# A change to a kernel

A Trainium2 kernel in raw Bass. Each change is traced through the code before it is run; then its result is given, and at the end why.

## The inputs

From the reference program:

~~~python
D_MODEL = 1024
BATCH = 1
SEQ = 512
DEPTH = 2
BRANCH_WIDTH = 512
N_BRANCHES = 3
SWA_Q_HEADS = 8
SWA_KV_HEADS = 2
SWA_GROUP = SWA_Q_HEADS // SWA_KV_HEADS
SWA_HEAD_DIM = BRANCH_WIDTH // SWA_Q_HEADS
WINDOW = 128
N_BUCKETS = 32
MAX_DISTANCE = 128
CONV_CHANNELS = BRANCH_WIDTH
CONV_WIDTH = 31
MLA_HEADS = 8
MLA_Q_RANK = 256
MLA_KV_RANK = 128
MLA_NOPE_DIM = 64
MLA_ROPE_DIM = 32
MLA_V_DIM = BRANCH_WIDTH // MLA_HEADS
ROPE_THETA = 10000.0
Q_BLOCK = 128
D_FF = 4 * D_MODEL
EPS = 1e-6
NEG_INF = -1e30
IN_SPLIT_SIZES = (
    SWA_Q_HEADS * SWA_HEAD_DIM,
    SWA_KV_HEADS * SWA_HEAD_DIM,
    SWA_KV_HEADS * SWA_HEAD_DIM,
    2 * CONV_CHANNELS,
    MLA_Q_RANK,
    MLA_KV_RANK,
    MLA_ROPE_DIM,
    N_BRANCHES * D_MODEL,
)
IN_COLS = sum(IN_SPLIT_SIZES)
IN_SPLIT_POINTS = tuple(sum(IN_SPLIT_SIZES[: i + 1]) for i in range(len(IN_SPLIT_SIZES) - 1))
GRID_W = 64
CTX_LEN = 256
F32 = jnp.float32
A_HEADS = 4
A_QK_DIM = 64
A_V_DIM = 2 * A_QK_DIM
def setup_inputs(seed=0):
    out = dict(first_inputs(seed))
    for name, value in second_inputs(seed + 1).items():
        if name != "x":
            out[name + "_2"] = value
    return out
def setup_inputs(seed=0):
    import zlib
    import numpy as np
    out = dict(_drawn_inputs(seed))
    spreads = {}
    factors = {'swa_sinks': 8.0,
     'g_q_norm': 8.0,
     'g_kv_norm': 5.289,
     'b_dw': 2.92,
     'b_conv_ln': 5.789,
     'l0_norm1_2': 4.492,
     'l0_lam_q1_2': 5.845,
     'l0_lam_k1_2': 3.059,
     'l0_lam_q2_2': 8.0,
     'l0_lam_k2_2': 8.0,
     'l0_subln_2': 5.529,
     'l0_w2_f_2': 8.0,
     'l0_w2_b_2': 8.0,
     'l0_a0_2': 8.0,
     'l0_lnx_w_2': 8.0,
     'l0_lnx_b_2': 30.43,
     'l1_norm1_2': 2.926,
     'l1_norm2_2': 3.063,
     'l1_conv_b_2': 28.349,
     'l1_a_log_f_2': 3.648,
     'l1_d_skip_2': 64.0,
     'l1_ssm_norm_2': 25.604,
     'l1_gk_b_f_2': 8.0,
     'l1_gk_b_b_2': 8.0,
     'l1_gla_norm_2': 8.0,
     'l0_norm2_2': 4.138}
    for name, (base, spread) in spreads.items():
        noise = np.random.default_rng([zlib.crc32(name.encode()), seed]).standard_normal(out[name].shape)
        drawn = base * np.exp(spread * noise) if base else spread * noise
        out[name] = __import__('jax').numpy.asarray(drawn.astype(out[name].dtype))
    for name, factor in factors.items():
        out[name] = (out[name] * factor).astype(out[name].dtype)
    return out
~~~

## The kernel

This version passes the check below. Parts that the changes do not touch are left out, as marked.

~~~python
import math
from contextlib import ExitStack
import numpy as np
import concourse.bass as bass
from concourse import mybir
F32 = mybir.dt.float32
F32R = mybir.dt.float32r
I32 = mybir.dt.int32
ALU = mybir.AluOpType
ACT = mybir.ActivationFunctionType
AX = mybir.AxisListType.X
P = 128
BANK = 512
D_MODEL, SEQ, CTX, DEPTH, D_FF = 1024, 512, 256, 2, 4096
# ... lines 15 to 19 left out
    parts, at, col = [], {}, 0
# ... lines 21 to 23 left out
        full = np.zeros((P, a.shape[1]), np.float32)
        full[:a.shape[0]] = a
        parts.append(full)
        at[name] = (col, a.shape[1])
# ... lines 28 to 35 left out
    spread, fold = np.zeros((P, P)), np.zeros((P, P))
# ... lines 37 to 108 left out
        for cm, _ in self.closing:
# ... lines 110 to 113 left out
        self.eng, self.done, self.n = eng, done, 0
# ... lines 115 to 121 left out
        self.ps = ctx.enter_context(nc.psum_tensor("banks", [P, 8, BANK], F32))
        part = [2, KD, P]
# ... lines 124 to 129 left out
        at = -(-self.nc.sbuf_base // 32) * 32
        whole = ctx.enter_context(self.nc.sbuf_tensor(name, shape, F32))
        views = []
        for part, dims in parts:
# ... lines 134 to 136 left out
    def const(self, name, rows=slice(0, P)):
        at, width = CONST_AT[name]
        return self.consts[rows, at:at + width]
# ... lines 140 to 143 left out
        self.kit, self.sources = kit, (first, second)
        self.landed, self.held = zip(*(kit.ph.held_sem(f"{name}_landed{s}") for s in range(2)))
    def __call__(self, sp):
        part = 2 * KD * P
        raw = self.kit.ring[:, 2 * part:4 * part].rearrange("p (s k n) -> p s k n", s=2, k=KD)
# ... lines 149 to 152 left out
class Split:
    def __init__(self, kit, name, tokens, in_place=None, low_place=None, fetch=None):
        self.fetch = fetch
        self.kit, self.name, self.tokens, self.in_place, self.x_lo = kit, name, tokens, in_place, low_place
        self.ctx = ExitStack()
    def __enter__(self):
        kit, nc, name, sem = self.kit, self.kit.nc, self.name, self.kit.ph.sem
        part = 2 * KD * P
        self.w_hi, self.w_lo = kit.w_hi, kit.w_lo
        self.raw = kit.ring[:, 2 * part:4 * part].rearrange("p (s k n) -> p s k n", s=2, k=KD)
        self.x_hi = self.in_place
        if self.in_place is None:
            self.x_hi = self.ctx.enter_context(nc.sbuf_tensor(f"{name}_x_hi", [P, KD, self.tokens], F32R))
        if self.x_lo is None:
            self.x_lo = self.ctx.enter_context(nc.sbuf_tensor(f"{name}_x_lo", [P, KD, self.tokens], F32R))
# ... lines 168 to 190 left out
    def round_x(self, act, x):
# ... lines 192 to 195 left out
        for k in range(KD + 1):
            if k < KD:
                act.activation(self.x_lo[:, k, :], x[:, k, :], ACT.Copy).then_inc(self.x_rounded, 1)
            if k > 0:
                act.wait_ge(self.x_cut, k)
                act.activation(self.x_hi[:, k - 1, :], x[:, k - 1, :], ACT.Copy).then_inc(self.x_ready, 1)
    def rest_of_x(self, dve, x):
        hi, done = (self.x_hi, self.x_ready) if self.in_place is None else (self.x_lo, self.x_cut)
# ... lines 204 to 207 left out
    def multiply(self, pe, i, t, x, banks, spans, per_turn=4, arriving=None):
        pe.wait_ge(self.w_ready, i * per_turn + (t + 1))
        x_hi, x_lo = x
        hi, lo = self.w_hi[:, t % 2], self.w_lo[:, t % 2]
        for k in range(KD):
# ... lines 213 to 232 stand in the diff
        with ph as block:
            @block.sync
            def _(sp):
                if split.fetch is None:
                    split.load(sp, 0, weights[:, :, 0:256])
                    split.load(sp, 1, weights[:, :, 256:512])
                def turn(i, pairs):
                    for s in range(pairs):
# ... lines 241 to 249 stand in the diff
                    following(sp)
            @block.tensor
            def _(pe):
                def turn(i, first, count=4):
                    for t in range(count):
# ... lines 255 to 271 stand in the diff
                split.round_x(act, rhs)
                split.round_weights(act, 0, 1)
                def turn(i, count, more):
                    for t in range(count):
                        if t < more:
                            act.wait_ge(summed, i * 4 + (t + 1))
# ... lines 278 to 285 stand in the diff
                split.rest_of_weights(dve, 0, 0)
                split.rest_of_x(dve, rhs)
                split.rest_of_weights(dve, 0, 1)
                def turn(i, count, more):
                    for t in range(count):
                        if t < more:
                            split.rest_of_weights(dve, i, t + 2)
                        if engine == "vector":
                            evacuation(dve, i, t)
# ... lines 295 to 302 stand in the diff
    ph, ps = kit.ph, kit.ps
    spans = spans_of(tokens)
    squares = out if squares is None else squares
# ... lines 306 to 308 left out
    squared, totalled, summed, stepped, rooted, spread, scaled, ended = (
# ... lines 310 to 393 left out
def attention(kit, name, units, p_buf, pt_buf, small, beside=()):
    ph, ps = kit.ph, kit.ps
    n = len(units)
    scored, stepped, maxed, exped, turned, copied, mixed, emitted = (
        ph.sem(f"{name}_{s}") for s in
        ("scored", "stepped", "maxed", "exped", "turned", "copied", "mixed", "emitted"))
# ... lines 400 to 405 left out
    exps = []
# ... lines 407 to 413 left out
    def col(u, k):
        c = (u % 4) * 8 + k
        return small[:, c:c + 1]
# ... lines 417 to 425 left out
            def turn(u):
                pe.wait_ge(exped, exps[u])
                for g in of_unit[u]:
                    _, first, count = groups[g]
                    if g >= 2:
                        pe.wait_ge(copied, g - 1)
                    for k in range(count):
                        c = (first + k) * P
                        mm = pe.transpose(ps[:, 4 + g % 2, k * P:(k + 1) * P],
                                          p_buf[:, u % 2, c:c + P], kit.const("ident"))
                    mm.then_inc(turned, 1)
# ... lines 437 to 463 left out
                dve.tensor_scalar(col(u, 1), col(u, 0), -unit["scale"], None, ALU.mult).then_inc(maxed, 1)
# ... lines 465 to 507 left out
def to_channels(kit, name, y_tok, blocks, out, gain=None, place=None, early=None):
    ph, ps = kit.ph, kit.ps
    turned, taken = ph.sem(f"{name}_turned"), ph.sem(f"{name}_taken")
# ... lines 511 to 548 left out
    nc, ph, ps = kit.nc, kit.ph, kit.ps
# ... lines 550 to 559 left out
        step, spread = sb("bias_step", [P, 8]), sb("bias_spread", [P, P])
# ... lines 561 to 563 left out
        angle, turns, sig = sb("angle", [P, SEQ]), sb("turns", [P, SEQ]), sb("c_sigmoid", [P, 16])
        small_in, consts_in, pos_in, pack_in, x_in, blank, filled = (
            ph.sem(f"open_{s}") for s in ("small", "consts", "pos", "pack", "x", "blank", "filled"))
        stepped, spread_out, cut, compared, made, taken, reduced, bent, rope_done, zeroed = (
            ph.sem(f"open_{s}") for s in ("stepped", "spread", "cut", "compared", "made", "taken", "reduced", "bent",
                                          "rope", "zeroed"))
# ... lines 570 to 671 left out
        self.w_in, self.x, self.staged, self.logits, self.ckv, self.kpe = w_in, x, staged, logits, ckv, kpe
# ... lines 673 to 678 left out
        self.rounded, self.ready, self.summed, self.emptied = (
            sem(n) for n in ("rounded", "ready", "summed", "emptied"))
        part = 2 * KD * P
        self.w_hi, self.w_lo = kit.w_hi, kit.w_lo
        self.raw = kit.ring[:, 2 * part:3 * part].rearrange("p (s k n) -> p s k n", s=2, k=KD)
        self.banks = [kit.ps[:, 5 + n, :] for n in range(2)]
# ... lines 685 to 687 left out
        at = AT_CKV + n * P if n < 2 else AT_GATES + (n - 2) * P
# ... lines 689 to 712 left out
    def multiply(self, pe, halves):
        for half in halves:
            n, k0 = half // 2, half % 2 * 4
            if k0 == 0:
                pe.wait_ge(self.ready, n + 1)
                if n >= 2:
                    pe.wait_ge(self.emptied, n - 1)
            hi, lo = self.w_hi[:, n % 2], self.w_lo[:, n % 2]
            x_hi, x_lo = self.x
            for k in range(k0, k0 + 4):
                for m, (w, x) in enumerate(((hi, x_hi), (hi, x_lo), (lo, x_hi))):
                    mm = pe.matmul(self.banks[n % 2], w[:, k, :], x[:, k, :], start=(k == 0 and m == 0),
                                   stop=(k == KD - 1 and m == 2))
            if k0:
                mm.then_inc(self.summed, 1)
    def evacuate(self, act, n):
        act.wait_ge(self.summed, n + 1)
        rows, out = slice(0, P), self.staged[:, n % 3, :]
        if n == 0:
            out = self.ckv
        elif n == 1:
            rows, out = slice(0, 32), self.kpe[0:32, :]
        elif n >= 5:
            act.wait_ge(self.stored[n % 3], 16 * ((n - 2) // 3))
        act.activation(out, self.banks[n % 2][rows, :], ACT.Copy).then_inc(self.emptied, 1)
# ... lines 738 to 753 left out
        self.done, self.held = kit.ph.held_sem("conv_tapped")
# ... lines 755 to 768 left out
def grouped_attention(kit, name, groups, gates, plan, taps, taps_per_group, y, opening=None, beside=None,
                      closing=None):
    ph, ps = kit.ph, kit.ps
# ... lines 772 to 776 left out
    scored, adjusted, stepped, maxed, exped, turned, copied, mixed, emitted, y_turned, y_taken = (
        ph.sem(f"{name}_{s}") for s in ("scored", "adjusted", "stepped", "maxed", "exped", "turned", "copied",
                                        "mixed", "emitted", "y_turned", "y_taken"))
    def col(u, k, m):
        at = u % 2 * 24 + 4 * k
        return small[:, at:at + m]
# ... lines 783 to 887 left out
                        dve.tensor_scalar(col(u, 1, m), col(u, 0, m), -g["scale"], None, ALU.mult).then_inc(maxed, 1)
# ... lines 889 to 912 left out
        self.kit, self.gates, self.load_bias, self.kpe, self.cos_sin = kit, gates, load_bias, kpe, cos_sin
        self.keys, self.gated = keys, gated
        self.spread, self.timed, self.folded, self.placed = (
            kit.ph.sem(f"kpe_{s}") for s in ("spread", "timed", "folded", "placed"))
# ... lines 917 to 944 left out
    nc, ph, ps = kit.nc, kit.ph, kit.ps
# ... lines 946 to 948 left out
    padded, turned, valued, swapped, bent, gated = (
        ph.sem(f"window_{s}") for s in ("padded", "v_turned", "valued", "swapped", "bent", "gated"))
# ... lines 951 to 1031 left out
    nc, ph, ps = kit.nc, kit.ph, kit.ps
# ... lines 1033 to 1036 left out
        averaged, summed, centred, squared, totalled, stepped, rooted, spread, normed, bent = (
            ph.sem(f"conv_{s}") for s in ("averaged", "summed", "centred", "squared", "totalled", "stepped",
                                          "rooted", "spread", "normed", "bent"))
# ... lines 1040 to 1094 left out
    nc, ph, ps = kit.nc, kit.ph, kit.ps
# ... lines 1096 to 1100 left out
    q_landed, kv_landed, negated, squared, totalled, summed, stepped, rooted, spread, normed, made, taken, timed = (
        ph.sem(f"lat_{s}") for s in ("q_landed", "kv_landed", "negated", "squared", "totalled", "summed", "stepped",
                                     "rooted", "spread", "normed", "made", "taken", "timed"))
# ... lines 1104 to 1225 left out
    ps = kit.ps
# ... lines 1227 to 1231 left out
        for first in range(0, MLA_HEADS, m):
# ... lines 1233 to 1251 left out
        self.raw = kit.ring[:, 2048:4096].rearrange("p (s k n) -> p s k n", s=2, k=4)
# ... lines 1253 to 1266 left out
    nc, ph, ps = kit.nc, kit.ph, kit.ps
    w_hi, w_lo = (nc.alloc_sbuf_tensor_at(f"merge_w{n}", [P, 2, 4, P], F32R, offset=kit.ring_at + n * 4096)
                  for n in range(2))
    w_rounded, w_ready, x_rounded, x_cut, x_ready, summed, bent, timed, added = (ph.sem(f"merge_{s}") for s in (
        "w_rounded", "w_ready", "x_rounded", "x_cut", "x_ready", "summed", "bent", "timed", "added"))
# ... lines 1272 to 1468 left out
    def banks(t):
        b = t % room * len(spans)
        return [ps[:, b + s, 0:w] for s, (_, w) in enumerate(spans)]
# ... lines 1472 to 1594 left out
    def value(self, turn, name):
        return turn * len(self.names) + (self.names.index(name) + 2)
    def before(self, turn):
        return turn * len(self.names) + 1
def over(column_block, n):
    return column_block.unsqueeze(1).broadcast_to([P, n, column_block.shape[-1]])
def along(columns, n):
    return columns.unsqueeze(2).broadcast_to([columns.shape[0], columns.shape[1], n])
# ... lines 1603 to 1615 left out
    def multiply(self, pe, q, i):
        n = 3 * q + i
        pe.wait_ge(self.landed[n % 2], 16 * (n // 2 + 1))
        for k in range(2):
            for j in range(4):
                mm = pe.matmul(self.kit.ps[32 * j:32 * j + 32, 4 + i, :], self.cvec[:, 2 * q + k, :],
                               self.chunks[:, n % 2, k, j * 512:(j + 1) * 512],
                               start=(q == 0 and k == 0), stop=(q == 3 and k == 1))
        mm.then_inc(self.used, 1)
# ... lines 1625 to 1795 left out
    def col(name, c):
        at = PACK2_AT[name] + c
        return pack2(slice(at, at + 1))
# ... lines 1799 to 1934 left out
        def turn(i, part, leading=True, trailing=True, before=None):
            started = part * chunks[0]
            for k in range(len(order)):
                if leading and order[k][0] == engine:
                    step(dirs[0], i, part, i + started, order[k][1])
                at = k - lag
                if at < 0 and before is not False and order[at][0] == engine:
                    j, p = before or (i - 1, part)
                    step(dirs[1], j, p, j + p * chunks[0], order[at][1])
                if at >= 0 and trailing and order[at][0] == engine:
                    step(dirs[1], i, part, i + started, order[at][1])
# ... lines 1946 to 1955 left out
    def banks(t, k, n=4, at=0):
        flat = ps[:, t.bank + k:t.bank + k + 2, :].rearrange("p b n -> p (b n)") if at + n > 8 else ps[:, t.bank + k, :]
        return flat[:, at * 64:(at + n) * 64].rearrange("p (q n) -> p q n", n=64)
    def offset(t, part, i):
        n, at = (CTX // 64, 0) if part == 0 else (SEQ // 64, CTX + 1)
        return i * 64 + at if t.fwd else i * -64 + (at + 64 * (n - 1))
# ... lines 1962 to 2020 left out
            def step(t, turn, at, part, name):
                wait = lambda s, n: act.wait_ge(s.done, s.value(turn, n))
                if name == "grown":
                    act.wait_ge(t.dve.done, t.dve.before(turn))
                    act.wait_ge(t.pe.done, t.pe.before(turn))
                    act.activation(t.own, t.cum[:, :, bass.ds(at, 64)], ACT.Exp)
                    ins = act.activation(t.grow, t.cum[:, :, bass.ds(at, 64)], ACT.Exp, scale=-1.0)
                elif name == "identity":
                    ins = act.activation(t.zx, over(kit.const("stack"), 8), ACT.Copy)
                elif name == "v_copied":
                    ins = act.activation(t.v_chunk, f[:, RW_V:RW_V + 4, bass.ds(at + 1, 64)], ACT.Copy)
                elif name == "tm":
                    wait(t.pe, "turned")
                    act.activation(t.k_b_tok, banks(t, 1, 8), ACT.Copy)
                    ins = act.activation(t.v_tok, banks(t, 2), ACT.Copy)
                elif name[:2] == "yl":
                    wait(t.pe, f"y{name[2:]}")
                    ins = act.activation(t.yl, banks(t, 0), ACT.Copy)
                elif name == "u":
                    wait(t.pe, "u")
                    ins = act.activation(t.u, banks(t, 2), ACT.Copy)
                elif name == "y":
                    wait(t.pe, "out")
                    ins = act.activation(t.y(at, part), banks(t, 0), ACT.Copy)
                ins.then_inc(t.act.done, 1)
# ... lines 2046 to 2102 left out
    def col(name, c):
        at = PACK2_AT[name] + c
        return pack2(slice(at, at + 1))
# ... lines 2106 to 2219 left out
SSM_Z, SSM_X, SSM_B, SSM_C = 0, 4, 8, 10
SSM_COLS, AT_DT, AT_GLA, AT_GD = 1536, 1536, 1552, 3088
def ssm_branch(kit, h, pack2, w_in, y, gd, fetch, following):
# ... lines 2223 to 2225 left out
    def col(name, c):
        at = PACK2_AT[name] + c
        return pack2(slice(at, at + 1))
# ... lines 2229 to 2231 left out
    with ExitStack() as ctx:
        def sb(name, shape):
            return ctx.enter_context(nc.sbuf_tensor(name, shape, F32))
# ... lines 2235 to 2237 left out
        with nc.sbuf_tensor("ssm_raw", [P, 12, WS + 4], F32) as raw:
            flat = raw[:, :, :].rearrange("p k n -> p (k n)")
# ... lines 2240 to 2253 stand in the diff
            act_steps = ph.sem("ssm_act_steps")
            with ph as block:
                @block.sync
                def _(sp):
                    sp.dma_start(w_small[:, :, 0:16], w_in[:, :, AT_DT:AT_GLA]).then_inc(loaded, 16)
                    sp.dma_start(w_small[:, :, 16:32], w_in[:, :, AT_GD:AT_GD + 16]).then_inc(loaded, 16)
# ... lines 2260 to 2279 left out
                def _(dve):
# ... lines 2281 to 2285 left out
                    chain(dve.scalar_tensor_tensor(out=dt[:, :, :], in0=sums, scalar=0.0, in1=dt[:, :, :],
                                                   op0=ALU.max, op1=ALU.add))
# ... lines 2288 to 2305 stand in the diff
                                          ALU.mult)
                @block.scalar
                def _(act):
# ... lines 2309 to 2316 left out
                        act.activation(gd[0:16, t0:t0 + w], ps[0:16, 1 + n, 0:w], ACT.Copy)
                    for c in range(8):
# ... lines 2319 to 2325 stand in the diff
        y_tok = sb("ssm_y", [P, SEQ // P, 512])
        state = sb("ssm_state", [P, 2, 512])
        la = sb("ssm_log_decay", [P, chunks, 16])
        work = ExitStack()
        with work:
            def wb(name, shape):
                return work.enter_context(nc.sbuf_tensor(name, shape, F32))
            la_wide = wb("la_wide", [P, 2, 8, P])
            lmat = wb("lmat", [P, 2, 8, P])
            b_tok = wb("b_tok", [P, 2, P])
            cb = wb("cb", [P, 2, 2, P])
            xdt, xw = wb("xdt", [P, 2, 512]), wb("xw", [P, 2, 512])
            cum, grown, end_decay, w_end = (wb(n, [P, 2, 8]) for n in ("ssm_cum", "ssm_grown", "ssm_ends", "ssm_w"))
            inter = wb("inter", [P, 2, 512])
            sl, dd, aa, mm_done = (ph.sem(f"ssd_{s}") for s in ("rated", "dve", "act", "pe"))
            n_ctx = CTX // P
# ... lines 2342 to 2344 left out
            with ph as block:
                steps = [(i, d) for i in range(chunks) for d in range(2)]
                PE_N, DVE_N, ACT_N = 3, 6, 3
                @block.tensor
                def _(pe):
                    for u, (i, d) in enumerate(steps):
                        c = order[d][i]
                        at = column(c)
                        mask = kit.const("j_le_i" if d == 0 else "j_ge_i")
                        latent = c >= n_ctx
                        if u >= 1:
                            pe.wait_ge(dd, 1 + DVE_N * u)
                            pe.wait_ge(aa, 1 + ACT_N * u)
# ... lines 2358 to 2371 stand in the diff
                        pe.wait_ge(dd, 1 + DVE_N * u + 5)
                        if latent:
                            for hd in range(8):
# ... lines 2375 to 2384 left out
                def _(act):
                    act.activation(end_decay[:, 0, :], kit.const("ones")[:, 0:8], ACT.Copy).then_inc(aa, 1)
                    for u, (i, d) in enumerate(steps):
                        c = order[d][i]
                        act.wait_ge(mm_done, PE_N * u + 1)
# ... lines 2390 to 2397 stand in the diff
                @block.vector
                def _(dve):
# ... lines 2400 to 2402 left out
                    dve.memset(state[:, :, :], 0.0).then_inc(dd, 1)
                    for u, (i, d) in enumerate(steps):
                        c = order[d][i]
                        latent = c >= n_ctx
# ... lines 2407 to 2437 stand in the diff
                            t = inter[:, d, :]
# ... lines 2439 to 2447 left out
                        dve.tensor_tensor(state[:, d, :], state[:, d, :], ps[:, 7, :], ALU.add).then_inc(dd, 1)
# ... lines 2449 to 2453 left out
        gated = ph.sem("ssm_y_gated")
# ... lines 2455 to 2467 left out
GLA_Q, GLA_K, GLA_V, GLA_G = 0, 2, 4, 8
CLIP = 80.0
def gla_branch(kit, h, gd, pack2, w_in, gk_up, y, fetch, following):
# ... lines 2471 to 2475 left out
    with ExitStack() as ctx:
        def sb(name, shape):
            return ctx.enter_context(nc.sbuf_tensor(name, shape, F32))
        proj = sb("gla_proj", [P, 12, T2])
# ... lines 2480 to 2488 stand in the diff
        up = ring[0:16, 0:512].rearrange("p (d n) -> p d n", d=2)
# ... lines 2490 to 2568 left out
        def offset(t, part, i):
            n, at = (CTX // 64, 0) if part == 0 else (SEQ // 64, CTX)
            return i * 64 + at if t.fwd else i * -64 + (at + 64 * (n - 1))
        def bank(t, k):
            return ps[:, t.bank + k, 0:256].rearrange("p (q n) -> p q n", q=2)
        parts = ((0, CTX // 64), (1, SEQ // 64))
        with ph as block:
            @block.tensor
            def _(pe):
                def step(t, turn, i, part, name):
                    m = t.big
                    if name == "att":
                        if part == 1:
                            pe.wait_ge(t.y_taken, i + 1)
                        pe.wait_ge(t.act.done, t.act.before(turn))
                        pe.wait_ge(t.dve.done, t.dve.value(turn, "bd"))
                        for q in range(2):
# ... lines 2586 to 2591 stand in the diff
                        for q in range(4):
                            mm = pe.transpose(ps[0:64, t.bank + 2, q * P:(q + 1) * P], t.v_chunk[:, q, :],
                                              kit.const("ident"))
                    else:
                        pe.wait_ge(t.act.done, t.act.value(turn, "tok"))
                        pe.wait_ge(t.dve.done, t.dve.value(turn, "masked"))
# ... lines 2598 to 2600 left out
                        if part == 1:
                            for q in range(2):
                                pe.matmul(bank(t, 0)[:, q, :], t.v_tok[:, q, :], m["att"][:, q, :],
# ... lines 2604 to 2617 stand in the diff
            def _(act):
                def step(t, turn, at, part, name):
                    m = t.big
                    if name == "whole":
                        act.wait_ge(t.pe.done, t.pe.before(turn))
                        act.wait_ge(t.dve.done, t.dve.before(turn))
                        ins = act.activation(t.exps[:, 2], t.cum[:, :, bass.ds(at, 64)], ACT.Exp)
                    elif name == "v_copied":
# ... lines 2626 to 2633 stand in the diff
                        act.activation(m["ke_tm"], bank(t, 1), ACT.Copy)
                        pairs = ps[0:64, t.bank + 2, :].rearrange("p (q e n) -> p q e n", q=2, e=2)
                        for e, half in enumerate(HALVES):
                            ins = act.activation(t.v_tok[half, :, :], pairs[:, :, e, :], ACT.Copy)
                    else:
                        act.wait_ge(t.pe.done, t.pe.value(turn, "out"))
                        out = outs[dirs.index(t)][:, :, bass.ds(at - CTX, 64)]
                        act.activation(out, ps[:, t.bank, 0:256].rearrange("p (q n) -> p q n", q=4),
                                       ACT.Copy).then_inc(t.y_taken, 1)
                        return
                    ins.then_inc(t.act.done, 1)
                for t in dirs:
                    act.activation(t.exps[:, 0], kit.const("ones").rearrange("p (q n) -> p q n", q=2),
                                   ACT.Copy).then_inc(t.act.done, 1)
                    act.activation(t.first, kit.const("ones")[:, 0:1], ACT.Copy).then_inc(t.y_taken, 1)
                for part, n in parts:
                    with act.Fori(0, n) as i:
                        turn = i + part * (CTX // 64)
                        for name in t.act.names + (("y",) if part == 1 else ()):
                            for t in dirs:
# ... lines 2654 to 2674 stand in the diff
                                ins = dve.tensor_tensor(out, x, t.exps[half, e], ALU.mult)
                    elif name == "masked":
                        dve.wait_ge(t.pe.done, t.pe.value(turn, "att"))
                        dve.tensor_copy(t.bearer, kit.const("ones")[:, 0:1])
                        ins = dve.copy_predicated(m["att"], over(kit.const(t.mask), 2).bitcast(mybir.dt.uint32),
                                                  bank(t, 0))
                    else:
# ... lines 2682 to 2691 stand in the diff
                    dve.memset(t.big["state"], 0.0).then_inc(t.zeroed, 1)
                    dve.memset(t.big["att"], 0.0).then_inc(t.dve.done, 1)
# ... lines 2694 to 2702 stand in the diff
            @block.sync
            def _(sp):
                following(sp)
            @block.vector
            def _(dve):
                for c in range(4):
                    dve.tensor_tensor(y[:, 4 + c, 0:SEQ], y[:, 4 + c, 0:SEQ], y_back[:, c, :], ALU.add)
                for c in range(4):
                    dve.wait_ge(bent, c + 1)
                    dve.tensor_tensor(proj[:, GLA_G + c, CTX:], proj[:, GLA_G + c, CTX:], half[:, c, :], ALU.mult)
            @block.scalar
            def _(act):
                for c in range(4):
                    act.activation(half[:, c, :], proj[:, GLA_G + c, CTX:], ACT.Sigmoid).then_inc(bent, 1)
# ... lines 2717 to 2719 left out
def second_block(kit, x2, d, pack_sb, cols, mods_of):
    nc, ph = kit.nc, kit.ph
    with ExitStack() as ctx:
        def sb(name, shape):
            return ctx.enter_context(nc.sbuf_tensor(name, shape, F32))
# ... lines 2725 to 2745 left out
        with nc.sbuf_tensor("mixed", [P, 8, T2], F32) as y_t:
# ... lines 2747 to 2752 left out
            with ExitStack() as rw:
                def rb(name, shape):
                    return rw.enter_context(nc.sbuf_tensor(name, shape, F32))
# ... lines 2756 to 2805 left out
        with nc.sbuf_tensor("mixed1", [P, 8, SEQ], F32) as y_t:
# ... lines 2807 to 2810 left out
            with nc.sbuf_tensor("gate_low", [P, T2], F32) as gd:
# ... lines 2812 to 2922 left out
~~~

## The check

Each version is built for the chip and then run in the instruction-level simulator with its race detector on. The run must end, and the outputs must be finite and agree with the reference within bounds. A version can fail by a data race, a semaphore race, a deadlock, NaN or inf, wrong values, a read of memory that it has not written, or a refusal by the build. The simulator fills memory that was never written with NaN and refuses most reads of bytes that still belong to an earlier tile.

## Change 1, to the kernel above

~~~diff
--- before.py
+++ after.py
@@ -213,20 +213,29 @@
             if arriving:
                 arriving(k)
             for (t0, w), bank in zip(spans, banks):
+                if bank is None:
+                    continue
                 for n, (a, b) in enumerate(((hi, x_hi), (hi, x_lo), (lo, x_hi))):
                     mm = pe.matmul(bank, a[:, k, :], b[:, k, t0:t0 + w],
                                    start=(k == 0 and n == 0), stop=(k == KD - 1 and n == 2))
         return mm
-def gemm(kit, name, weights, n_cols, rhs, tokens, evacuate, engine="scalar", following=None, settle=None, **places):
+def gemm(kit, name, weights, n_cols, rhs, tokens, evacuate, engine="scalar", following=None, settle=None, latent_only=(), **places):
     ph, ps = kit.ph, kit.ps
     n = n_cols // P
     turns = (n - 2) // 4
     rest = n - 4 * turns
     spans = spans_of(tokens)
     room = 4
-    def banks(t):
+    def banks(t, tile=None):
         b = t % room * len(spans)
-        return [ps[:, b + s, 0:w] for s, (_, w) in enumerate(spans)]
+        return [None if s == 0 and tile in latent_only else ps[:, b + s, 0:w] for s, (_, w) in enumerate(spans)]
+    def repeat(eng, first, end, turn):
+        if latent_only:
+            for i in range(first, end):
+                turn(i)
+        elif end > first:
+            with eng.Fori(first, end) as i:
+                turn(i)
     with Split(kit, name, tokens, **places) as split:
         summed = ph.sem(f"{name}_summed")
         emptied = ph.sem(f"{name}_emptied")
@@ -241,9 +250,7 @@
                         sp.wait_ge(split.w_ready, i * 4 + (2 * s - 2))
                         split.load(sp, s, weights[:, :, bass.ds(i * 512 + s * 256, 256)])
                 full = n // 4
-                if full > 1:
-                    with sp.Fori(1, full) as i:
-                        turn(i, 2)
+                repeat(sp, 1, full, lambda i: turn(i, 2))
                 turn(full, n % 4 // 2)
                 if following:
                     sp.wait_ge(split.w_ready, n)
@@ -255,17 +262,16 @@
                         if not first:
                             pe.wait_ge(emptied, i * 4 + (t + 1 - room))
                         arriving = (lambda k: pe.wait_ge(split.x_ready, k + 1)) if first and t == 0 else None
-                        split.multiply(pe, i, t, (split.x_hi, split.x_lo), banks(t), spans, arriving=arriving)\
+                        split.multiply(pe, i, t, (split.x_hi, split.x_lo),
+                                       banks(t, i * 4 + t if latent_only else None), spans, arriving=arriving)\
                             .then_inc(summed, 1)
                 turn(0, True)
                 full = n // 4
-                if full > 1:
-                    with pe.Fori(1, full) as i:
-                        turn(i, False)
+                repeat(pe, 1, full, lambda i: turn(i, False))
                 turn(full, False, n % 4)
             def evacuation(eng, i, t):
                 eng.wait_ge(summed, i * 4 + (t + 1))
-                evacuate(eng, i * 4 + t, banks(t)).then_inc(emptied, 1)
+                evacuate(eng, i * 4 + t, banks(t, i * 4 + t if latent_only else None)).then_inc(emptied, 1)
             @block.scalar
             def _(act):
                 split.round_weights(act, 0, 0)
@@ -278,8 +284,7 @@
                             split.round_weights(act, i, t + 2)
                         if engine == "scalar":
                             evacuation(act, i, t)
-                with act.Fori(0, turns) as i:
-                    turn(i, 4, 4)
+                repeat(act, 0, turns, lambda i: turn(i, 4, 4))
                 turn(turns, rest, rest - 2)
             @block.vector
             def _(dve):
@@ -295,8 +300,7 @@
                         if settle:
                             dve.wait_ge(emptied, i * 4 + (t + 1))
                             settle(dve, i, t)
-                with dve.Fori(0, turns) as i:
-                    turn(i, 4, 4)
+                repeat(dve, 0, turns, lambda i: turn(i, 4, 4))
                 turn(turns, rest, rest - 2)
 def norm(kit, name, x, tiles, tokens, gain, out, eps=EPS, shift=None, squares=None, group=None,
          factor=1.0, times=None, early=None, store=None):
@@ -2240,14 +2244,18 @@
             width = WS + 4
             def store(act, j, banks):
                 for n, ((t0, w), bank) in enumerate(zip(spans_of(T2), banks)):
+                    if bank is None:
+                        continue
                     ins = act.activation(flat[:, bass.ds(j * width + (2 + t0 + 2 * n), w)], bank, ACT.Copy)
                 return ins
             gemm(kit, "ssm_project", w_in[:, :, 0:SSM_COLS], SSM_COLS, h, T2, store,
-                 low_place=low_place, fetch=fetch)
+                 low_place=low_place, fetch=fetch, latent_only=(0, 1, 2, 3, 10, 11))
             w_small = ring[:, 0:KD * 32].rearrange("p (k n) -> p k n", k=KD)
             sums = ring[:, 256:256 + 16 * chunks].rearrange("p (c n) -> p c n", n=16)
             tmps = ring[:, 1024:1024 + 2 * WS].rearrange("p (u n) -> p u n", u=2)
             rate = ring[:, 512:528]
+            def start(c):
+                return CTX + 2 if c >= 6 else 0
             loaded, summed, stepped, acted, padded, tapped, bent, gated = (
                 ph.sem(f"ssm_{s}") for s in
                 ("loaded", "summed", "stepped", "acted", "padded", "tapped", "bent", "gated"))
@@ -2288,18 +2296,19 @@
                     dve.wait_ge(padded, 1)
                     for n in range(5):
                         for c in range(8):
-                            src = raw[:, SSM_X + c, n:n + WS]
-                            tap = col("conv_w", c * 5 + n)
+                            src = raw[:, SSM_X + c, n + start(c):n + WS]
+                            tap, out = col("conv_w", c * 5 + n), conv[:, c, start(c):]
                             if n == 0:
-                                op = dve.tensor_scalar(conv[:, c, :], src, tap, col("conv_b", c), ALU.mult, ALU.add)
+                                op = dve.tensor_scalar(out, src, tap, col("conv_b", c), ALU.mult, ALU.add)
                             else:
                                 dve.wait_ge(tapped, 8 * (n - 1) + c + 1)
-                                op = dve.scalar_tensor_tensor(out=conv[:, c, :], in0=src, scalar=tap,
-                                                              in1=conv[:, c, :], op0=ALU.mult, op1=ALU.add)
+                                op = dve.scalar_tensor_tensor(out=out, in0=src, scalar=tap,
+                                                              in1=out, op0=ALU.mult, op1=ALU.add)
                             op.then_inc(tapped, 1)
                     for c in range(8):
                         dve.wait_ge(bent, c + 1)
-                        dve.tensor_tensor(conv[:, c, :], conv[:, c, :], tmps[:, c % 2, :], ALU.mult).then_inc(gated, 1)
+                        out = conv[:, c, start(c):]
+                        dve.tensor_tensor(out, out, tmps[:, c % 2, start(c):], ALU.mult).then_inc(gated, 1)
                     for c in range(4):
                         dve.wait_ge(bent, 9 + c)
                         dve.tensor_tensor(gate[:, c, :], gate[:, c, :], raw[:, SSM_Z + c, width - 2 - SEQ:width - 2],
@@ -2319,7 +2328,8 @@
                         act.wait_ge(tapped, 32 + c + 1)
                         if c >= 2:
                             act.wait_ge(gated, c - 1)
-                        act.activation(tmps[:, c % 2, :], conv[:, c, :], ACT.Sigmoid).then_inc(bent, 1)
+                        act.activation(tmps[:, c % 2, start(c):], conv[:, c, start(c):], ACT.Sigmoid)\
+                            .then_inc(bent, 1)
                     for c in range(4):
                         act.activation(gate[:, c, :], raw[:, SSM_Z + c, width - 2 - SEQ:width - 2],
                                        ACT.Sigmoid).then_inc(bent, 1)
@@ -2358,14 +2368,17 @@
                         for q in range(4):
                             pe.transpose(ps[:, 0, q * P:(q + 1) * P], conv[:, q, at:at + P], kit.const("ident"))
                         for g in range(2):
-                            pe.transpose(ps[:, 1, g * P:(g + 1) * P], conv[:, 4 + g, at:at + P], kit.const("ident"))
-                        for g in range(2):
+                            mm = pe.transpose(ps[:, 1, g * P:(g + 1) * P], conv[:, 4 + g, at:at + P], kit.const("ident"))
+                        for g in range(2 if latent else 0):
                             mm = pe.matmul(ps[:, 1, (2 + g) * P:(3 + g) * P], conv[:, 4 + g, at:at + P],
                                            conv[:, 6 + g, at:at + P], start=True, stop=True)
                         mm.then_inc(mm_done, 1)
-                        pe.wait_ge(dd, 1 + DVE_N * u + 1)
-                        pe.matmul(ps[:, 2, 0:8], mask, la[:, c, 8 * d:8 * d + 8], start=True, stop=True)
-                        for hd in range(8):
+                        pe.wait_ge(dd, 1 + DVE_N * u + (1 if latent else 0))
+                        mm = pe.matmul(ps[:, 2, 0:8], mask, la[:, c, 8 * d:8 * d + 8], start=True, stop=True)
+                        if not latent:
+                            mm = pe.matmul(ps[:, 2, 8:16], kit.const("ones"), la[:, c, 8 * d:8 * d + 8],
+                                           start=True, stop=True)
+                        for hd in range(8 if latent else 0):
                             mm = pe.matmul(ps[:, 3 + hd // 4, (hd % 4) * P:(hd % 4 + 1) * P], la_wide[:, d, hd, :], mask,
                                            start=True, stop=True)
                         mm.then_inc(mm_done, 1)
@@ -2390,8 +2403,11 @@
                         act.activation(b_tok[:, :, :].rearrange("p g n -> p (g n)"), ps[:, 1, 0:256],
                                        ACT.Copy).then_inc(aa, 1)
                         act.wait_ge(dd, 1 + DVE_N * u + 2)
+                        act.activation(w_end[:, d, :], w_end[:, d, :], ACT.Exp)
+                        if c < n_ctx:
+                            act.activation(end_decay[:, d, :], end_decay[:, d, :], ACT.Exp).then_inc(aa, 2)
+                            continue
                         act.activation(grown[:, d, :], cum[:, d, :], ACT.Exp)
-                        act.activation(w_end[:, d, :], w_end[:, d, :], ACT.Exp)
                         act.activation(end_decay[:, d, :], end_decay[:, d, :], ACT.Exp).then_inc(aa, 1)
                         act.wait_ge(dd, 1 + DVE_N * u + 3)
                         act.activation(lmat[:, d, :, :], lmat[:, d, :, :], ACT.Exp).then_inc(aa, 1)
@@ -2407,31 +2423,37 @@
                         last = P - 1 if d == 0 else 0
                         if u >= 1:
                             dve.wait_ge(mm_done, PE_N * u)
-                        dve.tensor_copy(la_wide[:, d, :, :], along(la[:, c, 8 * d:8 * d + 8], P)).then_inc(dd, 1)
+                        if latent:
+                            dve.tensor_copy(la_wide[:, d, :, :], along(la[:, c, 8 * d:8 * d + 8], P)).then_inc(dd, 1)
                         dve.wait_ge(mm_done, PE_N * u + 2)
                         dve.wait_ge(aa, 1 + ACT_N * u)
                         spread = ps[:, 3:5, :].rearrange("p b (h n) -> p (b h) n", n=P)
+                        total = spread[:, :, last:last + 1].rearrange("p h n -> p (h n)") if latent else ps[:, 2, 8:16]
                         chain(dve.tensor_copy(cum[:, d, :], ps[:, 2, 0:8]))
-                        chain(dve.tensor_copy(end_decay[:, d, :], spread[:, :, last:last + 1].rearrange("p h n -> p (h n)")))
-                        dve.tensor_tensor(w_end[:, d, :], end_decay[:, d, :], cum[:, d, :], ALU.subtract).then_inc(dd, 1)
-                        for hd in range(8):
-                            ins = dve.tensor_scalar(lmat[:, d, hd, :], spread[:, hd, :], cum[:, d, hd:hd + 1], 0.0,
-                                                    ALU.subtract, ALU.min)
-                        ins.then_inc(dd, 1)
+                        chain(dve.tensor_copy(end_decay[:, d, :], total))
+                        dve.tensor_tensor(w_end[:, d, :], end_decay[:, d, :], cum[:, d, :], ALU.subtract)\
+                            .then_inc(dd, 1 if latent else 3)
+                        if latent:
+                            for hd in range(8):
+                                ins = dve.tensor_scalar(lmat[:, d, hd, :], spread[:, hd, :], cum[:, d, hd:hd + 1], 0.0,
+                                                        ALU.subtract, ALU.min)
+                            ins.then_inc(dd, 1)
                         dve.wait_ge(aa, 1 + ACT_N * u + 2)
                         chain(dve.tensor_tensor(xdt[:, d, :].rearrange("p (h n) -> p h n", h=8),
                                                 ps[:, 0, :].rearrange("p (h n) -> p h n", h=8),
                                                 along(dt[:, c, 8 * d:8 * d + 8], 64), ALU.mult))
-                        chain(dve.tensor_tensor(cb[:, d, :, :], ps[:, 1, 256:512].rearrange("p (g n) -> p g n", g=2),
-                                                over(kit.const("j_le_i" if d == 0 else "j_ge_i"), 2), ALU.mult))
+                        if latent:
+                            chain(dve.tensor_tensor(cb[:, d, :, :], ps[:, 1, 256:512].rearrange("p (g n) -> p g n", g=2),
+                                                    over(kit.const("j_le_i" if d == 0 else "j_ge_i"), 2), ALU.mult))
                         dve.tensor_tensor(xw[:, d, :].rearrange("p (h n) -> p h n", h=8),
                                           xdt[:, d, :].rearrange("p (h n) -> p h n", h=8),
-                                          along(w_end[:, d, :], 64), ALU.mult).then_inc(dd, 1)
-                        dve.wait_ge(aa, 1 + ACT_N * u + 3)
-                        for g in range(2):
-                            ins = dve.tensor_tensor(lmat[:, d, 4 * g:4 * g + 4, :], lmat[:, d, 4 * g:4 * g + 4, :],
-                                                    over(cb[:, d, g, :], 4), ALU.mult)
-                        ins.then_inc(dd, 1)
+                                          along(w_end[:, d, :], 64), ALU.mult).then_inc(dd, 1 if latent else 2)
+                        if latent:
+                            dve.wait_ge(aa, 1 + ACT_N * u + 3)
+                            for g in range(2):
+                                ins = dve.tensor_tensor(lmat[:, d, 4 * g:4 * g + 4, :], lmat[:, d, 4 * g:4 * g + 4, :],
+                                                        over(cb[:, d, g, :], 4), ALU.mult)
+                            ins.then_inc(dd, 1)
                         dve.wait_ge(mm_done, PE_N * u + 3)
                         if latent:
                             out = y_tok[:, c - n_ctx, :]
@@ -2480,9 +2502,12 @@
         flat = proj[:, :, :].rearrange("p k n -> p (k n)")
         def store(act, j, banks):
             for (t0, w), bank in zip(spans_of(T2), banks):
+                if bank is None:
+                    continue
                 ins = act.activation(flat[:, bass.ds(j * T2 + t0, w)], bank, ACT.Copy)
             return ins
-        gemm(kit, "gla_project", w_in[:, :, AT_GLA:AT_GD], 1536, h, T2, store, fetch=fetch)
+        gemm(kit, "gla_project", w_in[:, :, AT_GLA:AT_GD], 1536, h, T2, store, fetch=fetch,
+             latent_only=(0, 1, 8, 9, 10, 11))
         cum = [sb(f"gla_cum{d}", [P, 2, T2]) for d in range(2)]
         y_back = sb("gla_y_back", [P, 4, SEQ])
         bearer = sb("gla_bearer", [P, 4])
@@ -2586,6 +2611,9 @@
                             mm = pe.matmul(bank(t, 0)[:, q, :], m["ka"][:, q, :], m["qa"][:, q, :],
                                            start=True, stop=True)
                     elif name == "turned":
+                        if part == 0:
+                            pe.wait_ge(t.act.done, t.act.before(turn))
+                            pe.wait_ge(t.dve.done, t.dve.value(turn, "bd"))
                         pe.wait_ge(t.act.done, t.act.value(turn, "v_copied"))
                         for q in range(2):
                             pe.transpose(bank(t, 1)[:, q, :], m["ke"][:, q, :], kit.const("ident"))
@@ -2604,14 +2632,14 @@
                                           start=True, stop=False)
                                 mm = pe.matmul(bank(t, 0)[:, q, :], m["state"][:, q, :], m["qe"][:, q, :],
                                                start=False, stop=True)
-                    mm.then_inc(t.pe.done, 1)
+                    mm.then_inc(t.pe.done, 2 if part == 0 and name == "turned" else 1)
                 for t in dirs:
                     pe.wait_ge(t.zeroed, 1)
                     pe.transpose(ps[:, t.bank, 0:P], kit.const("ident"), kit.const("ident")).then_inc(t.pe.done, 1)
                 for part, n in parts:
                     with pe.Fori(0, n) as i:
                         turn = i + part * (CTX // 64)
-                        for name in t.pe.names:
+                        for name in t.pe.names[1 - part:]:
                             for t in dirs:
                                 step(t, turn, i, part, name)
             @block.scalar
@@ -2626,8 +2654,9 @@
                         ins = act.activation(t.v_chunk, proj[:, GLA_V:GLA_V + 4, bass.ds(at, 64)], ACT.Copy)
                     elif name == "grown":
                         act.wait_ge(t.dve.done, t.dve.value(turn, "args"))
-                        act.activation(t.exps[:, 0], t.args[:, 0], ACT.Exp)
-                        act.activation(t.exps[:, 1], t.args[:, 0], ACT.Exp, scale=-1.0)
+                        if part == 1:
+                            act.activation(t.exps[:, 0], t.args[:, 0], ACT.Exp)
+                            act.activation(t.exps[:, 1], t.args[:, 0], ACT.Exp, scale=-1.0)
                         ins = act.activation(t.exps[:, 3], t.args[:, 1], ACT.Exp)
                     elif name == "tok":
                         act.wait_ge(t.pe.done, t.pe.value(turn, "turned"))
@@ -2654,21 +2683,24 @@
                                 step(t, turn, offset(t, part, i), part, name)
             @block.vector
             def _(dve):
-                def step(t, turn, at, name):
+                def step(t, turn, at, part, name):
                     m = t.big
                     if name == "args":
                         dve.wait_ge(t.act.done, t.act.before(turn))
                         c = t.cum[:, :, bass.ds(at, 64)]
                         middle = t.cum[:, :, bass.ds(at + t.middle, 1)].broadcast_to([P, 2, 64])
                         end = t.cum[:, :, bass.ds(at + t.end, 1)].broadcast_to([P, 2, 64])
-                        dve.tensor_tensor(t.args[:, 0], c, middle, ALU.subtract).then_inc(t.mid, 1)
-                        dve.tensor_tensor(t.args[:, 1], end, c, ALU.subtract)
-                        dve.wait_ge(t.mid, turn * 2 + 1)
-                        ins = dve.tensor_scalar(t.args[:, 0], t.args[:, 0], CLIP, -CLIP, ALU.min, ALU.max)
+                        if part == 1:
+                            dve.tensor_tensor(t.args[:, 0], c, middle, ALU.subtract).then_inc(t.mid, 1)
+                        ins = dve.tensor_tensor(t.args[:, 1], end, c, ALU.subtract)
+                        if part == 1:
+                            dve.wait_ge(t.mid, turn * 2 + 1)
+                            ins = dve.tensor_scalar(t.args[:, 0], t.args[:, 0], CLIP, -CLIP, ALU.min, ALU.max)
                     elif name == "bd":
                         dve.wait_ge(t.pe.done, t.pe.before(turn))
                         dve.wait_ge(t.act.done, t.act.value(turn, "grown"))
-                        for n, src, e in (("qa", GLA_Q, 0), ("ka", GLA_K, 1), ("qe", GLA_Q, 2), ("ke", GLA_K, 3)):
+                        products = (("qa", GLA_Q, 0), ("ka", GLA_K, 1), ("qe", GLA_Q, 2), ("ke", GLA_K, 3))
+                        for n, src, e in products if part == 1 else products[3:]:
                             for half in HALVES:
                                 x = proj[half, src:src + 2, bass.ds(at, 64)]
                                 out = m[n][half, :, half]
@@ -2682,10 +2714,10 @@
                         dve.wait_ge(t.pe.done, t.pe.value(turn, "out"))
                         end = 63 if t.fwd else 0
                         ends = t.exps[:, 2, :, end:end + 1].broadcast_to([P, 2, P])
-                        dve.tensor_tensor(m["state"], m["state"], ends, ALU.mult).then_inc(t.mid, 1)
+                        dve.tensor_tensor(m["state"], m["state"], ends, ALU.mult).then_inc(t.mid, 2 - part)
                         dve.wait_ge(t.mid, turn * 2 + 2)
                         ins = dve.tensor_tensor(m["state"], m["state"], bank(t, 3), ALU.add)
-                    ins.then_inc(t.dve.done, 1)
+                    ins.then_inc(t.dve.done, 2 if part == 0 and name == "bd" else 1)
                 for t in dirs:
                     for n in ("qa", "ka", "qe", "ke"):
                         dve.memset(t.big[n], 0.0)
@@ -2694,9 +2726,9 @@
                 for part, n in parts:
                     with dve.Fori(0, n) as i:
                         turn = i + part * (CTX // 64)
-                        for name in t.dve.names:
+                        for name in t.dve.names if part == 1 else ("args", "bd", "state"):
                             for t in dirs:
-                                step(t, turn, offset(t, part, i), name)
+                                step(t, turn, offset(t, part, i), part, name)
         half = ring[:, 0:4 * SEQ].rearrange("p (c n) -> p c n", c=4)
         bent = ph.sem("gla_bent")
         with ph as block:
~~~

### Trace

1. Inventory, in diff order.
 - `gemm`/`multiply`: a bank may be None. `latent_only` tiles drop span 0, and `repeat` unrolls loops when the set is non-empty. Touches banks `t % 4 * 2 + s`, `summed`, `emptied`, `w_ready`.
 - SSM: `store` skips None; tiles 0-3, 10, 11 are latent only; `start(c)` trims conv, gating and sigmoid for channels 6, 7.
 - SSD PE: context steps drop the `cb` and `la_wide` matmuls and put a total in `ps[:, 2, 8:16]`.
 - SSD ACT: context steps drop `grown` and `lmat`; `aa` +2.
 - SSD DVE: context steps drop `la_wide`, `lmat`, `cb`; `dd` +3 and +2.
 - GLA: tiles 0, 1, 8-11 are latent only; part 0 drops `att`, `masked`, `qa`, `ka`, `qe`, two exps and `args[:, 0]`; `t.pe.done`, `t.dve.done` and `t.mid` get double increments.

2. Spans. Is span 0 exactly the context? `spans_of` is left out. SSM `store` places span n at `2 + t0 + 2*n`, and z is read at `width - 2 - SEQ:width - 2`. This fits 256 + 512 with two pad columns between: raw width 774, WS 770, latent at 260..771. Eight banks serve four turns of two spans, so each span has a bank of at most 512 fp32.

3. gemm counts, n = 12: turns = 2, rest = 4, full = 3. PE runs i = 0, then 1 and 2, then `turn(3, False, 0)`, which is empty. ACT runs i = 0, 1, then i = 2 with 4 tiles and 2 more roundings. Each tile still increments `summed` once and `emptied` once. Tile 0 (t=0) writes bank 1 only; tile 4 writes banks 0 and 1 after `emptied` 1; tile 10 (t=2) writes bank 5 only. Could a skipped bank hold a stale partial sum? Each used bank's first matmul has `start=(k == 0 and n == 0)`; the Trainium skill's PSUM page says that first matmul clears the bits and overwrites. `mm` comes from span 1, so it is bound. `arriving` runs before the bank loop, so its waits stay. For other callers `tile` is None and `None in ()` is false.

4. Unwritten raw context in tiles 0-3, 10, 11: who reads it? z reads 260..771 only. C (c = 6, 7) reads `raw[:, 10.., n + 258:n + 770]`, thus 258..769 at n = 0 and 262..773 at n = 4, with length 512 equal to `conv[:, c, 258:]`. Columns 258, 259, 772, 773 are pads; their writer is left out, and `dve.wait_ge(padded, 1)` still stands. The sigmoid, product and taps use the same slice. `tapped` stays at 40, `bent` and `gated` keep their counts. PE reads `conv[:, 6 + g, at:at + P]` only when latent; `column` is left out, but a latent chunk starts at column 258 in this layout. The read closes on that layout.

5. SSD context step u = 0. DVE: memset makes `dd` 1. PE transposes into banks 0 and 1, `mm_done` 1 on the last transpose. It then waits `dd` 1 and writes `ps[:, 2, 0:8]` and `8:16`, `mm_done` 2. Does the early read of `la` lose its producer? Formerly `dd` 2 came from `la_wide`, which itself read `la` with no wait between memset and copy at u = 0. Whatever orders `la` for DVE must therefore precede the memset in the omitted lines, so `dd` 1 is just as late.

6. Values on that step. DVE waits `mm_done` 2 and `aa` 1, chains `cum` and `end_decay`, writes `w_end`, and `dd` goes 1 to 4. ACT has made `aa` 2 after `b_tok`; its wait for `dd` 3 passes at 4. The two exps carry `aa` to 4. DVE waits `aa` 3, met only by that jump, so both exps are done. `xdt` is chained, `xw` takes `dd` to 6; PE waits 6, then `mm_done` 3; the state addition gives `dd` 7 = 1 + 6. Step u = 1 begins with `dd` 7, `aa` 4, as PE asks. First latent step u = 4: `dd` 25, `aa` 13, PE waits 26 from `la_wide`; ends at 31 and 16. All constants match.

7. Does the total equal the old one? Old: `spread` at `last`, where `j_le_i` at i = 127 or `j_ge_i` at i = 0 sums every token. The ones matrix is 128 wide (it fills `exps` as 2 x 64), so `ones.T @ la` gives that sum on all partitions. The second start in bank 2 clears bits, not data, and nothing accumulates there. `[P, 8]` reads have one PSUM input per DVE instruction. `grown`, `cb`, `lmat` are missing in context: their use lies under `if latent`. The PE/DVE bank-2 overlap is shut by `mm_done` 2 before and `dd` after.

8. GLA counts. PE names are att, turned, out; `value` gives 3·turn + 2, 3, 4. Part 0: `turned` +2, from 3·turn + 1 to + 3, which is what ACT `tok` awaits; `out` + 4. DVE names args, bd, masked, state give 4·turn + 2, 3, 4, 5. Part 0: args + 2, bd +2 to + 4, state + 5. PE `turned` wants bd (+3), `out` wants masked (+4): both met by bd. Turn 3 leaves pe.done 13 and dve.done 17, the part-1 starts at turn 4.

9. `mid`: part 0 state adds 2, met by `turn * 2 + 2`; turn 3 leaves 8; part 1 args at turn 4 gives 9 = `turn * 2 + 1`, state gives 10. No other increment can meet either wait.

10. The dropped `att` took its waits with it. `turned` regains `act.before` and bd. Bank 1 and 2 readers (ACT `tok`) are behind `act.before`; bank 3 (DVE state) is behind bd. Could a cycle arise? PE turned needs bd, bd needs grown, grown needs args, args needs the previous turn: acyclic.

11. Unwritten data in part 0: `args[:, 0]`, `exps[:, 1]`, `qa` and the rest are first read in part 1 after their writes; grown reads only `args[:, 1]` in part 0. `att` keeps its memset zeros until part 1. `y_taken` was only awaited in part 1. Proj Q context is read by no printed line; G is read from `CTX:`. Lines 2490 to 2568 are left out and could hold a whole-row pass over Q.

12. Increments of 2 and 3: the skill overview lists compute semaphores as stepping by 1, and the language's rule is "can". Nothing printed shows a refusal.

13. Weighing: the riskiest new access is the PE read of `la` before any `la_wide` copy, closed by `dd` 1 following in DVE program order whatever guards `la`. Remaining doubt sits in a hidden reader of Q's context and in the larger increments. The forecast is a pass.

Verdict before the run: it passes the check (chance of passing: 83 in 100).

### Result

The version passed the check. It also gave the right result on a Trainium2 chip.

## Why change 1 passed

A near version failed with a data race:

~~~text
RaceCondition: Single-core race (core 0)
WRITE(ssm_log_decay) without proper synchronization with prior op READ(ssm_log_decay) which is PE instruction #18946, but this WRITE is only synchronized with PE instructions through #18939.
Prior Instruction I-24194 :  PE Matmult out=[dt.float32@banks_set+1024:[[4096, 128], [1, 8]]] in=[dt.float32@ssm_log_decay_set:[[96, 128], [1, 8]], dt.float32@consts_set+2627:[[2883, 128], [1, 128]]] start_tensor_calc=True stop_tensor_calc=True tile_size=(128, 128) tile_position=(0, 0) 
[cut]
~~~

From that version to this one:

~~~diff
--- before.py
+++ after.py
@@ -2374,6 +2374,5 @@
                                            conv[:, 6 + g, at:at + P], start=True, stop=True)
                         mm.then_inc(mm_done, 1)
-                        if latent:
-                            pe.wait_ge(dd, 1 + DVE_N * u + 1)
+                        pe.wait_ge(dd, 1 + DVE_N * u + (1 if latent else 0))
                         mm = pe.matmul(ps[:, 2, 0:8], mask, la[:, c, 8 * d:8 * d + 8], start=True, stop=True)
                         if not latent:
~~~

The easiest place to break was the PE's first read of `la` on a context step. In those steps `la_wide` is no longer built, and its `.then_inc(dd, 1)` was what the PE waited for before `pe.matmul(ps[:, 2, 0:8], mask, la[...])`. Nothing else printed before that matmul at u = 0 waits on `dd`.

The line that keeps it right is `pe.wait_ge(dd, 1 + DVE_N * u + (1 if latent else 0))`. At u = 0 in context it asks for `dd` 1, which `dve.memset(state[:, :, :], 0.0).then_inc(dd, 1)` supplies. The writer of `la` is left out; likely its write is ordered before that memset in the unprinted lines ahead of it.

The near version had `if latent:` around the wait. Its message names a PE matmul that reads `ssm_log_decay` and writes eight columns at offset 1024, which is bank 2, columns 0:8: this matmul. The `ssm_log_decay` write that followed was synchronized with PE only through #18939, while the read is #18946. The message does not print the writer's engine.

The deciding rule is the language's: cross-engine dependencies need a wait. For later context steps the same wait asks 1 + 6u, which the `if u >= 1` wait already gives; the change bites at u = 0. Separately, a chip run of the passing version gave the right result.

The trace in hindsight. Step 5 decided it: it asked whether the early read of `la` loses its producer, and closed it with `dd` 1. The near run confirms that this wait carries the order. The recounted numbers stand: `dd` 1, 4, 6, 7 and `aa` 1, 2, 4 at u = 0; `t.pe.done` 13, `t.dve.done` 17 and `mid` 8 after GLA turn 3. 

Step 5 inferred `la`'s ordering from left-out lines before the memset. Step 2 took the spans from the unprinted `spans_of`, step 4 the unprinted `column` and pad writer, and step 6's u = 4 the unprinted `order`. The pass settles in the simulator that no unprinted reader of Q's context breaks the check and that increments of 2 and 3 are accepted by the build.

To carry over. When a step is dropped for some loop trips, list the waits that hung on its increment and check that the first trip's remaining reads still wait for their producer, here `la` read by the PE at u = 0.
